# A change to a kernel

A Trainium2 kernel in Tile. Each change is traced through the code before it is run; then its result is given, and at the end why.

## The inputs

From the reference program:

~~~python
D_MODEL = 1024
BATCH = 1
SEQ = 256
DEPTH = 1
HEAD_DIM = 64
MOBA_HEADS = 8
DSA_HEADS = 8
N_HEADS = MOBA_HEADS + DSA_HEADS
MIX_WIDTH = N_HEADS * HEAD_DIM
MOBA_WIDTH = MOBA_HEADS * HEAD_DIM
DSA_WIDTH = DSA_HEADS * HEAD_DIM
MOBA_BLOCK = 256
MOBA_TOPK = 3
IDX_HEADS = 4
IDX_DIM = 64
DSA_TOPK_MAX = 256
N_BUCKETS = 32
MAX_DISTANCE = 4096
PEER_HEADS = 8
PEER_NKEYS = 128
PEER_EXPERTS = PEER_NKEYS * PEER_NKEYS
PEER_DKEY = 256
PEER_TOPK = 16
Q_CHUNK = 128
T_CHUNK = 128
EPS = 1e-6
PROJ_SIZES = (MOBA_WIDTH, MOBA_WIDTH, MOBA_WIDTH, DSA_WIDTH, DSA_WIDTH, DSA_WIDTH,
              IDX_HEADS * IDX_DIM, IDX_DIM, IDX_HEADS)
PROJ_WIDTH = 3 * MOBA_WIDTH + 3 * DSA_WIDTH + IDX_HEADS * IDX_DIM + IDX_DIM + IDX_HEADS
kernel_name = 'hybrid_moba_dsa_peer_adaln'
_drawn_inputs = setup_inputs
def setup_inputs(seed: int = 0) -> dict:
    key = jax.random.key(seed)
    ks = jax.random.split(key, 14)
    f32 = jnp.float32
    nrm = lambda k, shape, s: jax.random.normal(k, shape, f32) * s
    return {
        'x': nrm(ks[0], (BATCH, SEQ, D_MODEL), 1.0),
        'c': nrm(ks[1], (BATCH, D_MODEL), 1.0),
        'w_ada': nrm(ks[2], (DEPTH, D_MODEL, 6 * D_MODEL), 0.5 * D_MODEL ** -0.5),
        'b_ada': nrm(ks[3], (DEPTH, 6 * D_MODEL), 0.02),
        'norm_attn': 1.0 + nrm(ks[4], (DEPTH, D_MODEL), 0.02),
        'norm_ffn': 1.0 + nrm(ks[5], (DEPTH, D_MODEL), 0.02),
        'w_in': nrm(ks[6], (DEPTH, D_MODEL, PROJ_WIDTH), D_MODEL ** -0.5),
        'w_out': nrm(ks[7], (DEPTH, MIX_WIDTH, D_MODEL), MIX_WIDTH ** -0.5),
        'rel_bias': nrm(ks[8], (N_HEADS, N_BUCKETS), 0.5),
        'peer_wq': nrm(ks[9], (DEPTH, D_MODEL, PEER_HEADS * PEER_DKEY), D_MODEL ** -0.5),
        'peer_subkeys': nrm(ks[10], (DEPTH, PEER_HEADS, 2, PEER_NKEYS, PEER_DKEY // 2), (PEER_DKEY // 2) ** -0.5),
        'peer_u': nrm(ks[11], (DEPTH, PEER_EXPERTS, D_MODEL), D_MODEL ** -0.5),
        'peer_v': nrm(ks[12], (DEPTH, PEER_EXPERTS, D_MODEL), PEER_HEADS ** -0.5),
        'norm_final': 1.0 + nrm(ks[13], (D_MODEL,), 0.02),
    }
def setup_inputs(seed=0):
    import zlib
    import numpy as np
    out = dict(_drawn_inputs(seed))
    spreads = {}
    factors = {'b_ada': 3.368, 'norm_attn': 6.521, 'norm_ffn': 6.376, 'norm_final': 2.739}
    for name, (base, spread) in spreads.items():
        noise = np.random.default_rng([zlib.crc32(name.encode()), seed]).standard_normal(out[name].shape)
        drawn = base * np.exp(spread * noise) if base else spread * noise
        out[name] = __import__('jax').numpy.asarray(drawn.astype(out[name].dtype))
    for name, factor in factors.items():
        out[name] = (out[name] * factor).astype(out[name].dtype)
    return out
~~~

## The kernel

This version passes the check below.

~~~python
from contextlib import ExitStack
import concourse.bass as bass
import concourse.tile as tile
from concourse import mybir
from concourse._compat import with_exitstack
FT = mybir.dt.float32
FR = mybir.dt.float32r
HT = mybir.dt.float16
BF = mybir.dt.bfloat16
U32 = mybir.dt.uint32
AF = mybir.ActivationFunctionType
OP = mybir.AluOpType
AX = mybir.AxisListType
T = 256
D = 1024
NK = 128
EPS = 1e-6
NEG = -1.0e30
SENT = -3.0e38
GSCALE = 32768.0
BUCKET_START = [0, 1, 2, 3, 4, 5, 6, 7, 8, 9, 10, 11, 12, 13, 14, 15, 16, 23, 32, 46, 64, 91, 128, 182]
CAND_N = [16 // (a + 1) for a in range(16)]
CAND_OFF = [sum(CAND_N[:a]) for a in range(16)]
NCAND = sum(CAND_N)
W_AT = {(1, 0): 6, (1, 1): 4, (0, 0): 0, (0, 1): 0}
W0BUFS = 12
XL_DVE = [1, 0, 1, 0, 1, 0, 1, 0]
@with_exitstack
def hybrid_kernel(ctx, tc, io, out, dbg=None):
    nc = tc.nc
    dbg = dbg or {}
    PS = bass.MemoryType.PSUM
    def pool(name, bufs=1, stack=ctx, **kw):
        return stack.enter_context(tc.tile_pool(name=name, bufs=bufs, **kw))
    cst = pool("cst")
    st = pool("st")
    hx = pool("hx")
    psum = pool("psum", space=PS)
    def bank(tag, bufs=1):
        return psum.tile([128, 512], FT, tag=tag, name=tag, bufs=bufs)
    def bank_a():
        return bank("pa", 2)
    def bank_b():
        return bank("pb", 2)
    pf_stack = ctx.enter_context(ExitStack())
    pf = pool("pf", stack=pf_stack)
    EARLY = 4
    seq = [io["wqk"][3 + k] for k in range(EARLY)]
    seq += [io["wv"][0, k] for k in range(4)]
    seq += [io["wqk"][k] for k in range(3 + EARLY, 11)]
    seq += [io["wqk"][k] for k in range(3)]
    seq += [io["wv"][1, k] for k in range(4)]
    seq += [io["wqk"][k] for k in range(11, 19)]
    seq += [io["wo"][k] for k in range(8)]
    seq += [io["wq"][k] for k in range(16)]
    N_PRE = len(seq)
    seq += [io["U"][k] for k in range(NK)]
    N_U = len(seq)
    seq += [io["V"][:, k, :] for k in range(NK)]
    at = {"load": 0, "split": 0, "use": 0}
    raws, parts = {}, {}
    def raw_tile():
        return st.tile([128, 1024], FT, tag="raw", name="raw", bufs=4)
    def load_next():
        k = at["load"]
        raws[k] = raw_tile()
        nc.sync.dma_start(raws[k], seq[k])
        at["load"] += 1
    def lo_engine(k):
        if k >= N_U:
            return nc.vector
        if k >= N_PRE:
            return nc.vector if k - N_PRE >= 36 and k % 5 == 0 else nc.gpsimd
        return nc.vector if k % 8 == 7 else nc.gpsimd
    def split(raw, lo_eng, pl=None, bufs=3):
        pl = pl or st
        hi = pl.tile([128, 1024], FR, tag="hi", name="hi", bufs=bufs)
        nc.scalar.activation(hi, raw, AF.Copy)
        lo = pl.tile([128, 1024], FR, tag="lo", name="lo", bufs=bufs)
        lo_eng.tensor_tensor(lo, raw, hi[:].bitcast(FT), op=OP.subtract)
        return hi, lo
    def ahead(nload, nsplit):
        while at["load"] < min(at["use"] + nload, len(seq)):
            load_next()
        while at["split"] < min(at["use"] + nsplit, len(seq)):
            k = at["split"]
            parts[k] = split(raws.pop(k), lo_engine(k))
            at["split"] += 1
    def take():
        ahead(5, 3)
        at["use"] += 1
        return parts.pop(at["use"] - 1)
    def mm3(ps, lh, ll, rh, rl, first, last):
        nc.tensor.matmul(ps, lh, rh, start=first, stop=False)
        nc.tensor.matmul(ps, lh, rl, start=False, stop=False)
        nc.tensor.matmul(ps, ll, rh, start=False, stop=last)
    small = cst.tile([128, 72], FT, name="small")
    nc.sync.dma_start(small, io["small"])
    cT, bada = small[:, 0:8], small[:, 8:56]
    nat, nff = small[:, 56:64], small[:, 64:72]
    oh = pf.tile([32, 256], FT, name="oh")
    nc.sync.dma_start(oh, io["onehot"])
    rbT = pf.tile([32, 16], FT, name="rbT")
    nc.sync.dma_start(rbT, io["rbT"])
    start = ctx.enter_context(ExitStack())
    start.enter_context(tc.manual_schedule())
    w0_stack = ctx.enter_context(ExitStack())
    w0 = pool("w0", stack=w0_stack)
    xT = hx.tile([128, 8, T], FT, name="xT")
    def ada_load(part, c):
        w = pf.tile([128, 1024], FT, tag="wada", name="wada", bufs=2)
        nc.sync.dma_start(w, io["w_ada"][c * 128:(c + 1) * 128, part * 1024:(part + 1) * 1024])
        return w
    nc.sync.dma_start(xT[:, 0:4, :], io["xT"][:, 0:4, :])
    nc.sync.dma_start(xT[:, 4:8, :], io["xT"][:, 4:8, :])
    first_w = {}
    for part, half in ((1, 0), (1, 1), (0, 0), (0, 1)):
        for c in range(8):
            if c == W_AT[part, half]:
                load_next()
            w = first_w[part, half, c] = w0.tile([128, 512], FT, tag="wada", name="wada", bufs=W0BUFS)
            col = part * 1024 + half * 512
            nc.sync.dma_start(w, io["w_ada"][c * 128:(c + 1) * 128, col:col + 512])
    sc = cst.tile([128, 8], FT, name="sc")
    tc.keep_in_program_order(nc.scalar.preload_act_table_set("natural_log_exp_and_others"))
    nc.scalar.activation(sc, cT, AF.Exp, scale=-1.0)
    nc.vector.tensor_scalar(sc, sc, 1.0, None, op0=OP.add)
    nc.vector.reciprocal(sc, sc)
    nc.vector.tensor_tensor(sc, sc, cT, op=OP.mult)
    jp = pf.tile([128, 128], FT, name="jp")
    nc.gpsimd.iota(jp, pattern=[[1, 128]], base=0, channel_multiplier=-1,
                   allow_small_or_imprecise_dtypes=True)
    ident = cst.tile([128, 128], FT, name="ident")
    nc.vector.tensor_scalar(ident, jp, 0.0, None, op0=OP.is_equal)
    ones = cst.tile([128, 128], FT, name="ones")
    nc.vector.memset(ones, 1.0)
    epsc = cst.tile([128, 1], FT, name="epsc")
    nc.vector.memset(epsc, EPS)
    offs = cst.tile([128, 2, 16], BF, name="offs")
    for a in range(16):
        nc.gpsimd.memset(offs[:, 0, a:a + 1], float(CAND_OFF[a]))
        nc.gpsimd.memset(offs[:, 1, a:a + 1], float(CAND_OFF[a] - (CAND_OFF[a - 1] if a else 0)))
    iota = cst.tile([128, 128], HT, name="iota")
    nc.gpsimd.iota(iota, pattern=[[1, 128]], base=0, channel_multiplier=0, allow_small_or_imprecise_dtypes=True)
    iotab = cst.tile([128, 16], BF, name="iotab")
    nc.gpsimd.iota(iotab, pattern=[[1, 16]], base=0, channel_multiplier=0, allow_small_or_imprecise_dtypes=True)
    mod = cst.tile([128, 48], FT, name="mod")
    amul = cst.tile([128, 2, 8], FT, name="amul")
    def rsqrt_steps(ps, m, y, t, scale):
        nc.vector.tensor_scalar(m, ps, scale, EPS, op0=OP.mult, op1=OP.add)
        nc.scalar.activation(t, ps, AF.Ln, bias=epsc, scale=scale)
        nc.scalar.activation(y, t, AF.Exp, scale=-0.5)
        yield None
        nc.vector.scalar_tensor_tensor(t, m, -0.5, y, op0=OP.mult, op1=OP.mult)
        nc.vector.tensor_tensor(t, t, y, op=OP.mult)
        nc.vector.scalar_tensor_tensor(y, t, 1.5, y, op0=OP.add, op1=OP.mult)
        yield y
    def rows_rsqrt_steps(ps, n):
        r3 = [pf.tile([128, T], FT, tag="r3", name="r3", bufs=4) for _ in range(3)]
        return rsqrt_steps(ps[:, :T], *r3, 1.0 / n)
    def rows_rsqrt(ps, n):
        return list(rows_rsqrt_steps(ps, n))[1]
    def ada_step(acc, w, c):
        if c == 0:
            nc.vector.tensor_scalar(acc, w, sc[:, c:c + 1], None, op0=OP.mult)
        else:
            nc.vector.scalar_tensor_tensor(acc, w, sc[:, c:c + 1], acc, op0=OP.mult, op1=OP.add)
    def acc_tile():
        return pf.tile([128, 1024], FT, tag="acc", name="acc", bufs=2)
    def ada_sum(part):
        acc = acc_tile()
        for c in range(8):
            ada_step(acc, ada_load(part, c), c)
        return acc
    def ada_half(part, acc, half):
        p = bank("c1" if half else "c2")
        for q in range(4):
            nc.tensor.transpose(p[:, q * 128:(q + 1) * 128], acc[:, (half * 4 + q) * 128:(half * 4 + q + 1) * 128], ident)
        s = slice(part * 8 + half * 4, part * 8 + half * 4 + 4)
        nc.vector.tensor_reduce(mod[:, s], p.rearrange("p (q k) -> p q k", q=4), axis=AX.X, op=OP.add)
        nc.vector.tensor_tensor(mod[:, s], mod[:, s], bada[:, s], op=OP.add)
    def ada_cols(part, acc):
        for half in range(2):
            ada_half(part, acc, half)
    def square_sum(ms, x, c):
        sq = pf.tile([128, T], FT, tag="sq", name="sq", bufs=2)
        nc.scalar.activation(sq, x[:, c, :], AF.Square)
        nc.tensor.matmul(ms[:, :T], ones, sq, start=(c == 0), stop=(c == 7))
    def scaled(xa, rstd, which):
        for c in range(8):
            nc.vector.scalar_tensor_tensor(xa[:, c, :], xT[:, c, :], amul[:, which, c:c + 1], rstd, op0=OP.mult, op1=OP.mult)
            yield c
    def shifted(xa, c, part, hi, lo):
        sh = mod[:, part * 8 + c:part * 8 + c + 1]
        nc.scalar.activation(hi[:, c, :], xa[:, c, :], AF.Identity, bias=sh)
        nc.vector.scalar_tensor_tensor(lo[:, c, :], xa[:, c, :], sh, hi[:, c, :].bitcast(FT), op0=OP.add, op1=OP.subtract)
    def h_tiles():
        return (hx.tile([128, 8, T], FR, tag="hh", name="hh"), hx.tile([128, 8, T], FR, tag="hl", name="hl"))
    def busy(n):
        p = bank_b()
        for _ in range(n):
            nc.tensor.matmul(p[:, :128], ident, ones, start=True, stop=True)
    fps = bank("c2")
    nc.tensor.matmul(fps[:16, :256], rbT, oh, start=True, stop=True)
    fr = pf.tile([16, 384], FT, name="fr")
    nc.gpsimd.memset(fr, NEG)
    nc.scalar.activation(fr[:, :256], fps[:16, :256], AF.Copy)
    xa = pf.tile([128, 8, T], FT, tag="yl", name="xa")
    xh = pf.tile([128, 8, T], FR, tag="yh", name="xh")
    xl = w0.tile([128, 8, T], FR, name="xl")
    acc1, acc0 = acc_tile(), acc_tile()
    ms = bank("c0")
    shr = cst.tile([128, 8, 2], FR, name="shr")
    cols = cst.tile([128, EARLY], FT, name="cols")
    early_w = []
    hh, hl = h_tiles()
    def ada_first(part, half, c):
        ada_step((acc1 if part else acc0)[:, half * 512:half * 512 + 512], first_w[part, half, c], c)
    def early_split():
        k = len(early_w)
        early_w.append(split(raws.pop(k), lo_engine(k), w0, EARLY))
        at["split"] += 1
        at["use"] += 1
    def early_mm(k, half):
        hi, lo = early_w[k]
        for c in range(half * 4, half * 4 + 4):
            w = slice(c * 128, c * 128 + 128)
            mm3(early_ps[k][:, :T], hi[:, w], lo[:, w], xh[:, c, :], xl[:, c, :], c == 0, c == 7)
    def early_shift(k, half):
        hi, lo = early_w[k]
        for c in range(half * 4, half * 4 + 4):
            for j, wt in enumerate((hi, lo)):
                nc.tensor.matmul(early_ps[k][:, T:T + 2], wt[:, c * 128:c * 128 + 128], shr[:, c, :],
                                 start=(c == 0 and j == 0), stop=(c == 7 and j == 1))
    def xa_half(half):
        s = slice(half * 4, half * 4 + 4)
        m = slice(8 + half * 4, 12 + half * 4)
        nc.vector.scalar_tensor_tensor(amul[:, 0, s], mod[:, m], 1.0, nat[:, s], op0=OP.add, op1=OP.mult)
        for c in range(half * 4, half * 4 + 4):
            nc.vector.scalar_tensor_tensor(xa[:, c, :], xT[:, c, :], amul[:, 0, c:c + 1], rstd, op0=OP.mult, op1=OP.mult)
            nc.scalar.activation(xh[:, c, :], xa[:, c, :], AF.Copy)
            (nc.vector if XL_DVE[c] else nc.gpsimd).tensor_tensor(xl[:, c, :], xa[:, c, :], xh[:, c, :].bitcast(FT), op=OP.subtract)
    def sh_half(half):
        s = slice(half * 4, half * 4 + 4)
        nc.scalar.activation(shr[:, s, 0], mod[:, s], AF.Copy)
        nc.vector.tensor_tensor(shr[:, s, 1], mod[:, s], shr[:, s, 0].bitcast(FT), op=OP.subtract)
        for c in range(half * 4, half * 4 + 4):
            shifted(xa, c, 0, hh, hl)
    for c in range(8):
        square_sum(ms, xT, c)
    for c in range(4):
        ada_first(1, 0, c)
    rs = rows_rsqrt_steps(ms, D)
    next(rs)
    ada_first(1, 0, 4)
    rstd = next(rs)
    for c in range(5, 8):
        ada_first(1, 0, c)
    early_split()
    ada_half(1, acc1, 0)
    xa_half(0)
    for c in range(8):
        ada_first(1, 1, c)
    early_ps = [bank_b(), bank_b(), bank("c3"), bank("c0")]
    early_mm(0, 0)
    early_split()
    early_mm(1, 0)
    ada_half(1, acc1, 1)
    xa_half(1)
    early_mm(0, 1)
    early_mm(1, 1)
    for k in (2, 3):
        early_split()
        early_mm(k, 0)
        early_mm(k, 1)
    for c in range(8):
        ada_first(0, 0, c)
    ada_half(0, acc0, 0)
    sh_half(0)
    for k in range(EARLY):
        early_shift(k, 0)
    ahead(5, 2)
    for c in range(8):
        ada_first(0, 1, c)
    ada_half(0, acc0, 1)
    sh_half(1)
    for k in range(EARLY):
        early_shift(k, 1)
        nc.vector.tensor_reduce(cols[:, k:k + 1], early_ps[k][:, T:T + 2], axis=AX.X, op=OP.add)
    start.close()
    w0_stack.close()
    at_stack = ctx.enter_context(ExitStack())
    pa = pool("pa", stack=at_stack)
    dp = pool("dp", stack=at_stack, space=bass.MemoryType.DRAM)
    frd = dp.tile([16, 384], FT, name="frd")
    nc.sync.dma_start(frd, fr)
    bias = pa.tile([128, 16, T], FT, name="bias")
    fa = frd[:]
    for g in range(2):
        nc.sync.dma_start(bias[:, 8 * g:8 * g + 8, :],
                          bass.AP(tensor=fa.tensor, offset=fa.offset + 8 * g * 384, ap=[[1, 128], [384, 8], [1, T]]))
    def rev(ap):
        return ap.rearrange("p (g n) -> p g n", g=2)[:, :, ::-1]
    def evacuate(dst, ps, back, shift=None):
        src = rev(ps[:, :T]) if back else ps[:, :T].rearrange("p (g n) -> p g n", g=2)
        dst = dst.rearrange("p (g n) -> p g n", g=2)
        if shift is None:
            nc.scalar.activation(dst, src, AF.Copy)
        else:
            nc.scalar.activation(dst, src, AF.Identity, bias=shift)
    def proj(dst, back=False):
        hi, lo = take()
        ps = bank_a()
        for c in range(8):
            w = slice(c * 128, c * 128 + 128)
            mm3(ps[:, :T], hi[:, w], lo[:, w], hh[:, c, :], hl[:, c, :], c == 0, c == 7)
        evacuate(dst, ps, back)
    v = pa.tile([128, 2, 1024], FT, tag="v", name="v")
    yh = pf.tile([128, 8, T], FR, tag="yh", name="yh")
    yl = pf.tile([128, 8, T], FR, tag="yl", name="yl")
    smask = pa.tile([128, 384], FT, name="smask")
    SPANS = ((0, 256), (256, 128))
    def vproj(g):
        pv = [bank_a() for _ in range(2)]
        for k in range(4):
            hi, lo = take()
            for c2 in range(2):
                c = 2 * k + c2
                w = slice(c2 * 512, c2 * 512 + 512)
                for tt in range(2):
                    ts = slice(tt * 128, tt * 128 + 128)
                    mm3(pv[tt], hh[:, c, ts], hl[:, c, ts], hi[:, w], lo[:, w], c == 0, c == 7)
        for tt in range(2):
            nc.scalar.activation(v[:, tt, g * 512:(g + 1) * 512], pv[tt], AF.Copy)
    def queries(i):
        qT = pa.tile([128, T], FT, tag="qT", name="qT", bufs=3)
        kT = pa.tile([128, T], FT, tag="kT", name="kT", bufs=3)
        if 2 * i < EARLY:
            for k, dst in ((2 * i, qT), (2 * i + 1, kT)):
                evacuate(dst, early_ps[k], not k % 2, cols[:, k:k + 1])
        else:
            proj(qT, back=True)
            proj(kT)
        return qT, kT
    def softmax(i, qT, kT):
        out = []
        for hh2 in range(2):
            head = 2 * i + hh2
            r = slice(hh2 * 64, hh2 * 64 + 64)
            ps = bank_b()
            nc.tensor.matmul(ps[:, 0:256], qT[r, 128:256], kT[r, :], start=True, stop=True)
            nc.tensor.matmul(ps[:, 256:384], qT[r, 0:128], kT[r, 0:128], start=True, stop=True)
            s = pa.tile([128, 384], FT, tag="s", name="s", bufs=2)
            nc.vector.scalar_tensor_tensor(s[:, 0:256], ps[:, 0:256], 0.125, bias[:, head, :], op0=OP.mult, op1=OP.add)
            nc.vector.scalar_tensor_tensor(s[:, 256:384], ps[:, 256:384], 0.125, bias[:, head, 128:256],
                                           op0=OP.mult, op1=OP.add)
            if i >= 4:
                nc.vector.tensor_tensor(s, s, smask, op=OP.add)
            mx = pa.tile([128, 8], FT, tag="mx", name="mx", bufs=4)
            p = pa.tile([128, 384], FT, tag="p", name="p", bufs=5)
            for k, (a, n) in enumerate(SPANS):
                nc.vector.tensor_reduce(mx[:, k:k + 1], s[:, a:a + n], axis=AX.X, op=OP.max, negate=True)
                nc.scalar.activation(p[:, a:a + n], s[:, a:a + n], AF.Exp, bias=mx[:, k:k + 1], accum_out=mx[:, 2 + k:3 + k])
            nc.vector.reciprocal(mx[:, 4:6], mx[:, 2:4])
            for k, (a, n) in enumerate(SPANS):
                nc.vector.tensor_scalar(p[:, a:a + n], p[:, a:a + n], mx[:, 4 + k:5 + k], None, op0=OP.mult)
            out.append(p)
        return out
    def values(i, ps2):
        py = bank("c3")
        for hh2, p in enumerate(ps2):
            r = slice(hh2 * 64, hh2 * 64 + 64)
            pt = bank("c0" if hh2 == 0 else "c2")
            nc.tensor.transpose(pt[:, 0:128], p[:, 256:384], ident)
            nc.tensor.transpose(pt[:, 128:256], p[:, 0:128], ident)
            nc.tensor.transpose(pt[:, 256:384], p[:, 128:256], ident)
            pT = pa.tile([128, 384], FT, tag="pT", name="pT", bufs=2)
            nc.scalar.activation(pT, pt[:, :384], AF.Copy)
            hs = slice((2 * i + hh2) * 64, (2 * i + hh2) * 64 + 64)
            nc.tensor.matmul(py[r, 0:256], v[:, 0, hs], rev(pT[:, 0:256]), start=True, stop=False)
            nc.tensor.matmul(py[r, 128:256], v[:, 1, hs], pT[:, 383:255:-1], start=False, stop=True)
        nc.scalar.activation(yh[:, i, :], py[:, :T], AF.Copy)
        nc.vector.tensor_tensor(yl[:, i, :], py[:, :T], yh[:, i, :].bitcast(FT), op=OP.subtract)
    IX = {}
    def indexer():
        iq = [pa.tile([128, T], FT, name=f"iq{i}") for i in range(2)]
        for i in range(2):
            proj(iq[i], back=True)
        ik = pa.tile([128, T], FT, name="ik")
        proj(ik)
        IX.update(iq=iq, ik=ik)
    def indexer_norm():
        iq, ik = IX["iq"], IX["ik"]
        raw = pa.tile([128, 32], FT, name="iwraw")
        nc.sync.dma_start(raw, io["wiw"])
        wh = pa.tile([128, 32], FR, name="iwh")
        nc.scalar.activation(wh, raw, AF.Copy)
        wl = pa.tile([128, 32], FR, name="iwl")
        nc.vector.tensor_tensor(wl, raw, wh[:].bitcast(FT), op=OP.subtract)
        pw = bank_a()
        for c in range(8):
            w = slice(c * 4, c * 4 + 4)
            mm3(pw[:4, :T], wh[:, w], wl[:, w], hh[:, c, :], hl[:, c, :], c == 0, c == 7)
        iwT = pa.tile([4, T], FT, name="iwT")
        nc.scalar.activation(iwT.rearrange("p (g n) -> p g n", g=2), rev(pw[:4, :T]), AF.Copy, scale=0.5)
        IX["iwT"] = iwT
        sq = pf.tile([128, T], FT, tag="sq", name="sq", bufs=2)
        nc.scalar.activation(sq, ik, AF.Square)
        pm = bank("c1")
        nc.tensor.matmul(pm[:, :T], ones[:64, :], sq[:64, :], start=True, stop=True)
        nc.vector.tensor_tensor(ik, ik, rows_rsqrt(pm, 64), op=OP.mult)
    def indexer_top():
        iq, ik, iwT = IX["iq"], IX["ik"], IX["iwT"]
        pw2 = bank_a()
        for tt in range(2):
            nc.tensor.transpose(pw2[:, tt * 4:tt * 4 + 4], iwT[:, tt * 128:tt * 128 + 128], ident[:4, :4])
        iw = pa.tile([128, 8], FT, name="iw")
        nc.vector.tensor_copy(iw, pw2[:, :8])
        work = [pa.tile([128, 384], FT, name=f"wk{i}") for i in range(2)]
        nc.gpsimd.memset(work[0], 0.0)
        for (a, n), base in zip(SPANS, (255, 127)):
            nc.gpsimd.affine_select(work[0][:, a:a + n], work[0][:, a:a + n], pattern=[[-1, n]],
                                    compare_op=OP.is_ge, fill=SENT, base=base, channel_multiplier=-1)
        for h in range(4):
            ps = bank_b()
            r = slice((h % 2) * 64, (h % 2) * 64 + 64)
            nc.tensor.matmul(ps[:, 0:256], iq[h // 2][r, 128:256], ik[r, :], start=True, stop=True)
            nc.tensor.matmul(ps[:, 256:384], iq[h // 2][r, 0:128], ik[r, 0:128], start=True, stop=True)
            rel = pa.tile([128, 384], FT, tag="rel", name="rel", bufs=1)
            nc.scalar.activation(rel, ps[:, :384], AF.Relu)
            src, dst = work[h % 2], work[(h + 1) % 2]
            for (a, n), tt in zip(SPANS, (1, 0)):
                nc.vector.scalar_tensor_tensor(dst[:, a:a + n], rel[:, a:a + n], iw[:, tt * 4 + h:tt * 4 + h + 1],
                                               src[:, a:a + n], op0=OP.mult, op1=OP.add)
        cur = work[0]
        for rnd in range(8):
            m8 = pa.tile([128, 2, 8], FT, tag="m8", name="m8", bufs=2)
            nxt = work[(rnd + 1) % 2]
            for k, (a, n) in enumerate(SPANS):
                nc.vector.max(m8[:, k, :], cur[:, a:a + n])
                nc.vector.match_replace(nxt[:, a:a + n], m8[:, k, :], cur[:, a:a + n], SENT)
            cur = nxt
        nc.vector.tensor_scalar(smask, cur, SENT, NEG, op0=OP.not_equal, op1=OP.mult)
    QK, P = {}, {}
    def A(i):
        QK[i] = queries(i)
    def S(i):
        P[i] = softmax(i, *QK.pop(i))
    def B(i):
        values(i, P.pop(i))
    A(0); A(1)
    vproj(0)
    S(0)
    g1 = ada_sum(2)
    A(2); S(1); B(0); A(3); S(2); B(1)
    indexer()
    S(3); B(2)
    indexer_norm()
    ada_cols(2, g1)
    vproj(1)
    B(3)
    indexer_top()
    A(4); A(5); S(4)
    sc2 = ada_sum(4)
    A(6); S(5); B(4)
    A(7); S(6); B(5)
    ada_cols(4, sc2)
    S(7); B(6)
    nc.vector.scalar_tensor_tensor(amul[:, 1, :], mod[:, 32:40], 1.0, nff, op0=OP.add, op1=OP.mult)
    B(7)
    ms = bank("c0")
    for db in range(8):
        if db == 1:
            sh2 = ada_sum(3)
        if db == 6:
            ada_cols(3, sh2)
        hi, lo = take()
        ps = bank_a()
        for c in range(8):
            w = slice(c * 128, c * 128 + 128)
            mm3(ps[:, :T], hi[:, w], lo[:, w], yh[:, c, :], yl[:, c, :], c == 0, c == 7)
        nc.vector.scalar_tensor_tensor(xT[:, db, :], ps[:, :T], mod[:, 16 + db:17 + db], xT[:, db, :],
                                       op0=OP.mult, op1=OP.add)
        if db:
            square_sum(ms, xT, db - 1)
    square_sum(ms, xT, 7)
    subT = pa.tile([128, 16, NK], FT, tag="v", name="subT")
    nc.sync.dma_start(subT, io["subT"])
    xa = pf.tile([128, 8, T], FT, tag="yl", name="xa")
    hh, hl = h_tiles()
    for c in scaled(xa, rows_rsqrt(ms, D), 1):
        shifted(xa, c, 3, hh, hl)
    rt_stack = ctx.enter_context(ExitStack())
    rt = pool("rt", stack=rt_stack, side="right")
    def top16(x, vals, idx):
        nc.vector.max(vals[:, 0:8], x)
        nc.vector.max_index(idx[:, 0:8], vals[:, 0:8], x)
        nc.vector.match_replace(x, vals[:, 0:8], x, SENT)
        nc.vector.max(vals[:, 8:16], x)
        nc.vector.max_index(idx[:, 8:16], vals[:, 8:16], x)
    sv = rt.tile([128, 2, 16, 16], FT, name="sv")
    si = rt.tile([128, 2, 16, 16], U32, name="si")
    def scores(hp, qT):
        ps = bank_b()
        for tt in range(2):
            nc.tensor.matmul(ps[:, tt * 128:(tt + 1) * 128], qT[:, tt * 128:tt * 128 + 128], subT[:, hp, :],
                             start=True, stop=True)
        s = rt.tile([128, 2, NK], FT, tag="sk", name="sk", bufs=4)
        nc.scalar.activation(s.rearrange("p a n -> p (a n)"), ps[:, :T], AF.Copy)
        for tt in range(2):
            top16(s[:, tt, :], sv[:, tt, hp, :], si[:, tt, hp, :])
    def pq_tile():
        return pa.tile([128, T], FT, tag="qT", name="pq", bufs=3)
    ahead(5, 2)
    two = [take(), take()]
    pss = [bank_a(), bank_a()]
    for c in range(8):
        w = slice(c * 128, c * 128 + 128)
        for (hi, lo), ps in zip(two, pss):
            mm3(ps[:, :T], hi[:, w], lo[:, w], hh[:, c, :], hl[:, c, :], c == 0, c == 7)
    pq = []
    for ps in pss:
        pq.append(pq_tile())
        nc.scalar.activation(pq[-1], ps[:, :T], AF.Copy)
    for hp in range(16):
        if hp < 14:
            pq.append(pq_tile())
            proj(pq[-1])
        scores(hp, pq.pop(0))
    at_stack.close()
    pf_stack.close()
    i1T = cst.tile([128, T], FT, name="i1T")
    i2T = cst.tile([128, T], FT, name="i2T")
    ghT = cst.tile([128, T], FT, name="ghT")
    glT = cst.tile([128, T], FT, name="glT")
    sides = []
    def route(tt):
        cand = rt.tile([128, 8, NCAND], FT, tag="cand", name="cand")
        sif = rt.tile([128, 16, 16], FT, tag="sif", name="sif")
        cv = rt.tile([128, 8, 16], FT, tag="cv", name="cv")
        cp = rt.tile([128, 8, 16], U32, tag="cp", name="cp")
        svh = sv[:, tt].rearrange("p (h q) k -> p h q k", q=2)
        def cands():
            for a in range(8):
                n = CAND_N[a]
                nc.vector.tensor_tensor(cand[:, :, CAND_OFF[a]:CAND_OFF[a] + n], svh[:, :, 1, 0:n],
                                        svh[:, :, 0, a:a + 1].to_broadcast([128, 8, n]), op=OP.add)
            nc.vector.tensor_tensor(cand[:, :, CAND_OFF[8]:NCAND], svh[:, :, 0, 8:16],
                                    svh[:, :, 1, 0:1].to_broadcast([128, 8, 8]), op=OP.add)
            nc.vector.tensor_copy(sif, si[:, tt])
        sides.append((cands, 2.2))
        for h in range(8):
            sides.append((lambda h=h: top16(cand[:, h, :], cv[:, h, :], cp[:, h, :]), 0.8))
        def gates():
            e = rt.tile([128, 8, 16], FT, tag="e", name="e")
            z = rt.tile([128, 8], FT, tag="z", name="z")
            nc.vector.tensor_tensor(e, cv, cv[:, :, 0:1].to_broadcast([128, 8, 16]), op=OP.subtract)
            nc.scalar.activation(e, e, AF.Exp)
            nc.vector.tensor_reduce(z, e, axis=AX.X, op=OP.add)
            nc.vector.reciprocal(z, z)
            nc.vector.scalar_tensor_tensor(e, e, GSCALE, z[:, :, None].to_broadcast([128, 8, 16]), op0=OP.mult, op1=OP.mult)
            st8["e"] = e
        sides.append((gates, 1.0))
        st8 = {}
        def gatesT():
            p = bank("c0")
            nc.tensor.transpose(p[:, :128], st8["e"].rearrange("p h k -> p (h k)"), ident)
            ts = slice(tt * 128, tt * 128 + 128)
            g16 = rt.tile([128, 128], HT, tag="g16", name="g16")
            nc.vector.tensor_copy(g16, p[:, :128])
            nc.vector.tensor_copy(ghT[:, ts], g16)
            nc.vector.tensor_tensor(glT[:, ts], p[:, :128], ghT[:, ts], op=OP.subtract)
        def big(name):
            return rt.tile([128, 8, 16, 16], BF, tag="big", name=name, bufs=2)
        def bk(x):
            return x[:, :, :, None].to_broadcast([128, 8, 16, 16])
        def ba(x):
            return x[:, :, None, :].to_broadcast([128, 8, 16, 16])
        def dec0():
            sih = sif.rearrange("p (h q) k -> p h q k", q=2)
            c = rt.tile([128, 8, 16], BF, tag="cb", name="cb")
            nc.vector.tensor_copy(c, cp)
            d0 = rt.tile([128, 8, 16], BF, tag="d0", name="d0")
            nc.vector.tensor_copy(d0[:, :, 0:1], sih[:, :, 0, 0:1])
            nc.vector.tensor_tensor(d0[:, :, 1:16], sih[:, :, 0, 1:16], sih[:, :, 0, 0:15], op=OP.subtract)
            x1 = rt.tile([128, 8, 16], BF, tag="x1", name="x1")
            nc.vector.tensor_copy(x1, sih[:, :, 1, :])
            st8.update(c=c, d0=d0, x1=x1)
        def dec1():
            st8["ge"] = ge = big("ge")
            nc.vector.tensor_tensor(ge, bk(st8["c"]), offs[:, 0, None, None, :].to_broadcast([128, 8, 16, 16]), op=OP.is_ge)
        def red(name, m):
            r = rt.tile([128, 8, 16], FT, tag=name, name=name)
            nc.vector.tensor_reduce(r, m, axis=AX.X, op=OP.add)
            return r
        def dec2():
            m = big("m")
            nc.vector.tensor_tensor(m, st8["ge"], ba(st8["d0"]), op=OP.mult)
            st8["i1"] = red("i1", m)
        def dec3():
            m = big("m")
            nc.vector.tensor_tensor(m, st8["ge"], offs[:, 1, None, None, :].to_broadcast([128, 8, 16, 16]), op=OP.mult)
            o = red("o", m)
            b = rt.tile([128, 8, 16], BF, tag="b", name="b")
            nc.vector.tensor_tensor(b, st8["c"], o, op=OP.subtract)
            st8["b"] = b
        def dec4():
            eq = big("eq")
            nc.vector.tensor_tensor(eq, bk(st8["b"]), iotab[:, None, None, :16].to_broadcast([128, 8, 16, 16]), op=OP.is_equal)
            m = big("m")
            nc.vector.tensor_tensor(m, eq, ba(st8["x1"]), op=OP.mult)
            st8["i2"] = red("i2", m)
        def dec5():
            ts = slice(tt * 128, tt * 128 + 128)
            for nm, dst in (("i1", i1T), ("i2", i2T)):
                p = bank("c0")
                nc.tensor.transpose(p[:, :128], st8[nm].rearrange("p h k -> p (h k)"), ident)
                nc.vector.tensor_copy(dst[:, ts], p[:, :128])
        sides.extend([(dec0, 0.6), (dec1, 2.5), (gatesT, 0.6), (dec2, 4.0), (dec3, 4.2), (dec4, 6.5), (None, 3.0), (dec5, 0.5)])
    route(0)
    route(1)
    SPL = 96
    sa_pool = pool("sa")
    storeA = sa_pool.tile([128, SPL, T], FT, name="storeA")
    sb_pool = None
    ph_stack = ctx.enter_context(ExitStack())
    ph = pool("phu", stack=ph_stack)
    J0 = 36
    gdone = 0
    spend = 0.0
    def pieces(j0, j1):
        if j0 < SPL:
            yield storeA, j0, j0, min(j1, SPL)
        if j1 > SPL:
            yield storeB, max(j0, SPL) - SPL, max(j0, SPL), j1
    done = 0
    def weights(g, j):
        t0 = 4 * g
        o = ph.tile([128, 3, 4, 128], HT, tag="oh", name="oh", bufs=2)
        w = bank_b()
        for q in range(4):
            t = t0 + q
            nc.vector.tensor_scalar(o[:, 0, q, :], iota, i1T[:, t:t + 1], None, op0=OP.is_equal)
            nc.vector.tensor_scalar(o[:, 1, q, :], iota, i2T[:, t:t + 1], ghT[:, t:t + 1], op0=OP.is_equal, op1=OP.mult)
            nc.vector.tensor_scalar(o[:, 2, q, :], iota, i2T[:, t:t + 1], glT[:, t:t + 1], op0=OP.is_equal, op1=OP.mult)
            qs = slice(q * 128, q * 128 + 128)
            nc.tensor.matmul(w[:, qs], o[:, 0, q, :], o[:, 1, q, :], start=True, stop=False)
            nc.tensor.matmul(w[:, qs], o[:, 0, q, :], o[:, 2, q, :], start=False, stop=True)
        wv = w.rearrange("p (q i) -> p i q", q=4)
        for s, a, lo_, hi_ in pieces(0, j):
            dst = s[:, a:a + hi_ - lo_, t0:t0 + 4]
            nc.vector.scalar_tensor_tensor(dst, wv[:, lo_:hi_, :], 1.0 / GSCALE, dst, op0=OP.mult, op1=OP.mult)
        for s, a, lo_, hi_ in pieces(j, 128):
            nc.scalar.activation(s[:, a:a + hi_ - lo_, t0:t0 + 4], wv[:, lo_:hi_, :], AF.Copy, scale=1.0 / GSCALE)
    def row(j):
        return storeA[:, j, :] if j < SPL else storeB[:, j - SPL, :]
    for j in range(128):
        spend += 2.4
        while sides and sides[0][1] <= spend:
            f, cost = sides.pop(0)
            spend -= cost
            if f:
                f()
        if j == J0:
            assert not sides
            rt_stack.close()
            sb_pool = pool("sb", side="right")
            storeB = sb_pool.tile([128, 128 - SPL, T], FT, name="storeB")
        while gdone < 64 and gdone < (j - J0 + 1) * 64 / (120 - J0):
            weights(gdone, j)
            gdone += 1
            done = 4 * gdone
        hi, lo = take()
        ps = bank_a()
        for c in range(8):
            w = slice(c * 128, c * 128 + 128)
            mm3(ps[:, :T], hi[:, w], lo[:, w], hh[:, c, :], hl[:, c, :], c == 0, c == 7)
        r = row(j)
        if done < T:
            nc.scalar.activation(r[:, done:], ps[:, done:T], AF.Gelu)
        if done:
            gt = ph.tile([128, T], FT, tag="gt", name="gt", bufs=2)
            nc.scalar.activation(gt[:, :done], ps[:, :done], AF.Gelu)
            nc.vector.tensor_tensor(r[:, :done], gt[:, :done], r[:, :done], op=OP.mult)
    ph_stack.close()
    ph = pool("phv", reuse_waits="tile")
    tc.keep_in_program_order(nc.scalar.preload_act_table_set("natural_log_exp_and_others"))
    acc = [bank(f"c{i}") for i in range(4)]
    x2 = hx.tile([128, 2, D], FT, tag="hh", name="x2")
    rows = hx.tile([128, 2, D], FT, tag="hl", name="rows")
    tail = []
    for j in range(128):
        r = row(j)
        wh = ph.tile([128, T], FR, tag="wh", name="wh", bufs=3)
        wl = ph.tile([128, T], FR, tag="wl", name="wl", bufs=3)
        nc.scalar.activation(wh, r, AF.Copy)
        nc.vector.tensor_tensor(wl, r, wh[:].bitcast(FT), op=OP.subtract)
        hi, lo = take()
        def vmm(tt, half, j=j, wh=wh, wl=wl, hi=hi, lo=lo):
            ts = slice(tt * 128, tt * 128 + 128)
            w = slice(half * 512, half * 512 + 512)
            mm3(acc[tt * 2 + half], wh[:, ts], wl[:, ts], hi[:, w], lo[:, w], j == 0, j == 127)
        if j < 125:
            for k in range(4):
                vmm(k // 2, k % 2)
        else:
            tail.append(vmm)
        if j in (5, 7):
            for tt in (j // 2 - 2,):
                for half in range(2):
                    p = bank_a()
                    for q in range(4):
                        nc.tensor.transpose(p[:, q * 128:(q + 1) * 128], xT[:, half * 4 + q, tt * 128:tt * 128 + 128], ident)
                    nc.scalar.activation(x2[:, tt, half * 512:half * 512 + 512], p, AF.Copy)
        if 4 <= j < 12:
            c = j - 4
            w = raw_tile()
            nc.sync.dma_start(w, io["w_ada"][c * 128:(c + 1) * 128, 5 * 1024:6 * 1024])
            if c == 0:
                nc.vector.tensor_scalar(rows[:, 0, :], w, sc[:, 0:1], None, op0=OP.mult)
            else:
                nc.vector.scalar_tensor_tensor(rows[:, 0, :], w, sc[:, c:c + 1], rows[:, 0, :], op0=OP.mult, op1=OP.add)
        if j == 12:
            b5 = raw_tile()[0:1, :]
            nc.sync.dma_start(b5, io["b_ada"][:, 5 * 1024:6 * 1024])
            nc.vector.tensor_tensor(rows[0:1, 0, :], rows[0:1, 0, :], b5, op=OP.add)
            for half in range(2):
                p = bank_a()
                nc.tensor.matmul(p, ones, rows[:, 0, half * 512:half * 512 + 512], start=True, stop=True)
                nc.scalar.activation(rows[:, 1, half * 512:half * 512 + 512], p, AF.Copy)
            nf = io["norm_final"]
            nc.sync.dma_start(rows[:, 0, :], bass.AP(tensor=nf.tensor, offset=nf.offset, ap=[[0, 128], [1, D]]))
    for k in range(4):
        for vmm in tail:
            vmm(k // 2, k % 2)
    for tt in range(2):
        o = raw_tile()
        sq2 = raw_tile()
        on = st.tile([128, 1024], FT, tag="hi", name="on", bufs=3)
        q = ph.tile([128, 8], FT, tag="q", name="q", bufs=2)
        for half in range(2):
            w = slice(half * 512, half * 512 + 512)
            nc.vector.tensor_tensor(o[:, w], acc[tt * 2 + half], rows[:, 1, w], op=OP.mult)
            nc.vector.tensor_tensor(o[:, w], o[:, w], x2[:, tt, w], op=OP.add)
            nc.scalar.activation(sq2[:, w], o[:, w], AF.Square, accum_out=q[:, half:half + 1])
            (nc.vector if half else nc.gpsimd).tensor_tensor(on[:, w], o[:, w], rows[:, 0, w], op=OP.mult)
        nc.vector.tensor_tensor(q[:, 2:3], q[:, 0:1], q[:, 1:2], op=OP.add)
        rs = list(rsqrt_steps(q[:, 2:3], q[:, 3:4], q[:, 4:5], q[:, 5:6], 1.0 / D))[1]
        for half in range(2):
            w = slice(half * 512, half * 512 + 512)
            if half:
                nc.vector.tensor_scalar(on[:, w], on[:, w], rs, None, op0=OP.mult)
                nc.sync.dma_start(out[tt * 128:tt * 128 + 128, w], on[:, w])
            else:
                nc.scalar.activation(on[:, w], on[:, w], AF.Copy, scale=rs)
                nc.scalar.dma_start(out[tt * 128:tt * 128 + 128, w], on[:, w])
def kernel(**inputs):
    import numpy as np
    import concourse.bacc as bacc
    from concourse.bass_utils import run_bass_kernel_spmd
    arrays = layout(inputs)
    nc = bacc.Bacc("TRN2", target_bir_lowering=False, num_devices=1)
    io = {n: nc.dram_tensor(n, a.shape, mybir.dt.from_np(a.dtype), kind="ExternalInput").ap() for n, a in arrays.items()}
    out = nc.dram_tensor("out_0_dram", (T, D), FT, kind="ExternalOutput").ap()
    with tile.TileContext(nc) as tc:
        hybrid_kernel(tc, io, out)
    r = run_bass_kernel_spmd(nc, [arrays], core_ids=[0])
    return np.asarray(r.results[0]["out_0_dram"]).reshape(1, T, D)
def layout(inputs):
    import numpy as np
    a = {n: np.asarray(v) for n, v in inputs.items()}
    def cols(w, idx):
        return w[:, idx].reshape(8, 128, -1).transpose(1, 0, 2).reshape(128, -1)
    w_in = a["w_in"][0]
    r = np.arange
    qk = [3072 + r(128), 3200 + r(128), np.concatenate([3328 + r(64)] * 2)]
    for base in (0, 1536):
        for i in range(4):
            qk += [base + 128 * i + r(128), base + 512 + 128 * i + r(128)]
    wv = [[cols(w_in[:, b:b + 512], r(512)).reshape(128, 4, 1024)[:, k] for k in range(4)] for b in (1024, 2560)]
    col = lambda v: v.reshape(-1, 128).T
    onehot = np.zeros((32, 256), np.float32)
    for m in range(256):
        onehot[max(b for b, d in enumerate(BUCKET_START) if d <= 255 - m), m] = 1.0
    res = {
        "xT": a["x"][0].T.reshape(8, 128, T).transpose(1, 0, 2),
        "small": np.concatenate([col(a["c"][0]), col(a["b_ada"][0]), col(a["norm_attn"][0]), col(a["norm_ffn"][0])], 1),
        "w_ada": a["w_ada"][0],
        "b_ada": a["b_ada"],
        "norm_final": a["norm_final"],
        "onehot": onehot,
        "rbT": a["rel_bias"].T,
        "wqk": np.stack([cols(w_in, i) for i in qk]),
        "wiw": cols(w_in, 3392 + r(4)),
        "wv": np.stack([np.stack(x) for x in wv]),
        "wo": np.stack([cols(a["w_out"][0], 128 * i + r(128)) for i in range(8)]),
        "wq": np.stack([cols(a["peer_wq"][0], 128 * i + r(128)) for i in range(16)]),
        "subT": a["peer_subkeys"][0].reshape(16, NK, 128).transpose(2, 0, 1),
        "U": a["peer_u"][0].reshape(NK, NK, 8, 128).transpose(1, 3, 2, 0).reshape(NK, 128, 1024),
        "V": a["peer_v"][0].reshape(NK, NK, D),
    }
    return {n: np.ascontiguousarray(v) for n, v in res.items()}
~~~

## The check

Each version is built for the chip and then run in the instruction-level simulator with its race detector on. The run must end, and the outputs must be finite and agree with the reference within bounds. A version can fail by a data race, a semaphore race, a deadlock, NaN or inf, wrong values, a read of memory that it has not written, or a refusal by the build. The simulator fills memory that was never written with NaN and refuses most reads of bytes that still belong to an earlier tile. Tile gives a tile its slot at its first write; tiles of one tag take their slots in the order in which the code first writes them, while other ready work may be reordered; a deadlock over slots is found when the kernel is built.

## Change 1, to the kernel above

~~~diff
--- before.py
+++ after.py
@@ -22,9 +22,13 @@
 CAND_N = [16 // (a + 1) for a in range(16)]
 CAND_OFF = [sum(CAND_N[:a]) for a in range(16)]
 NCAND = sum(CAND_N)
-W_AT = {(1, 0): 6, (1, 1): 4, (0, 0): 0, (0, 1): 0}
-W0BUFS = 12
-XL_DVE = [1, 0, 1, 0, 1, 0, 1, 0]
+W_AT = [(1, 0, 6), (1, 1, 0), (1, 1, 4), (0, 0, 0), (0, 0, 4)]
+W0BUFS = 16
+BUSY0 = 13
+BUSY1 = 10
+BUSY2 = 8
+XL_DVE = [1, 1, 1, 1, 1, 0, 1, 0]
+ADA_PE = {(1, 0): (0, 2, 4), (1, 1): (0, 1, 2, 3), (0, 0): (0, 1), (0, 1): (0, 1)}
 @with_exitstack
 def hybrid_kernel(ctx, tc, io, out, dbg=None):
     nc = tc.nc
@@ -116,11 +120,13 @@
     first_w = {}
     for part, half in ((1, 0), (1, 1), (0, 0), (0, 1)):
         for c in range(8):
-            if c == W_AT[part, half]:
+            if (part, half, c) in W_AT:
                 load_next()
             w = first_w[part, half, c] = w0.tile([128, 512], FT, tag="wada", name="wada", bufs=W0BUFS)
             col = part * 1024 + half * 512
             nc.sync.dma_start(w, io["w_ada"][c * 128:(c + 1) * 128, col:col + 512])
+    ones = cst.tile([128, 128], FT, name="ones")
+    nc.vector.memset(ones, 1.0)
     sc = cst.tile([128, 8], FT, name="sc")
     tc.keep_in_program_order(nc.scalar.preload_act_table_set("natural_log_exp_and_others"))
     nc.scalar.activation(sc, cT, AF.Exp, scale=-1.0)
@@ -132,8 +138,6 @@
                    allow_small_or_imprecise_dtypes=True)
     ident = cst.tile([128, 128], FT, name="ident")
     nc.vector.tensor_scalar(ident, jp, 0.0, None, op0=OP.is_equal)
-    ones = cst.tile([128, 128], FT, name="ones")
-    nc.vector.memset(ones, 1.0)
     epsc = cst.tile([128, 1], FT, name="epsc")
     nc.vector.memset(epsc, EPS)
     offs = cst.tile([128, 2, 16], BF, name="offs")
@@ -160,8 +164,8 @@
         return rsqrt_steps(ps[:, :T], *r3, 1.0 / n)
     def rows_rsqrt(ps, n):
         return list(rows_rsqrt_steps(ps, n))[1]
-    def ada_step(acc, w, c):
-        if c == 0:
+    def ada_step(acc, w, c, first):
+        if first:
             nc.vector.tensor_scalar(acc, w, sc[:, c:c + 1], None, op0=OP.mult)
         else:
             nc.vector.scalar_tensor_tensor(acc, w, sc[:, c:c + 1], acc, op0=OP.mult, op1=OP.add)
@@ -170,7 +174,7 @@
     def ada_sum(part):
         acc = acc_tile()
         for c in range(8):
-            ada_step(acc, ada_load(part, c), c)
+            ada_step(acc, ada_load(part, c), c, c == 0)
         return acc
     def ada_half(part, acc, half):
         p = bank("c1" if half else "c2")
@@ -183,7 +187,7 @@
         for half in range(2):
             ada_half(part, acc, half)
     def square_sum(ms, x, c):
-        sq = pf.tile([128, T], FT, tag="sq", name="sq", bufs=2)
+        sq = pf.tile([128, T], FT, tag="sq", name="sq", bufs=4)
         nc.scalar.activation(sq, x[:, c, :], AF.Square)
         nc.tensor.matmul(ms[:, :T], ones, sq, start=(c == 0), stop=(c == 7))
     def scaled(xa, rstd, which):
@@ -199,23 +203,53 @@
     def busy(n):
         p = bank_b()
         for _ in range(n):
-            nc.tensor.matmul(p[:, :128], ident, ones, start=True, stop=True)
-    fps = bank("c2")
-    nc.tensor.matmul(fps[:16, :256], rbT, oh, start=True, stop=True)
-    fr = pf.tile([16, 384], FT, name="fr")
-    nc.gpsimd.memset(fr, NEG)
-    nc.scalar.activation(fr[:, :256], fps[:16, :256], AF.Copy)
+            nc.tensor.matmul(p[:, :128], ones, ones, start=True, stop=True)
     xa = pf.tile([128, 8, T], FT, tag="yl", name="xa")
     xh = pf.tile([128, 8, T], FR, tag="yh", name="xh")
     xl = w0.tile([128, 8, T], FR, name="xl")
-    acc1, acc0 = acc_tile(), acc_tile()
+    acc0, acc1 = acc_tile(), acc_tile()
     ms = bank("c0")
     shr = cst.tile([128, 8, 2], FR, name="shr")
     cols = cst.tile([128, EARLY], FT, name="cols")
     early_w = []
     hh, hl = h_tiles()
-    def ada_first(part, half, c):
-        ada_step((acc1 if part else acc0)[:, half * 512:half * 512 + 512], first_w[part, half, c], c)
+    v = None
+    def vproj_steps(g):
+        pv = [bank_a() for _ in range(2)]
+        for k in range(4):
+            hi, lo = take()
+            for c2 in range(2):
+                c = 2 * k + c2
+                w = slice(c2 * 512, c2 * 512 + 512)
+                for tt in range(2):
+                    ts = slice(tt * 128, tt * 128 + 128)
+                    mm3(pv[tt], hh[:, c, ts], hl[:, c, ts], hi[:, w], lo[:, w], c == 0, c == 7)
+            yield None
+        for tt in range(2):
+            nc.scalar.activation(v[:, tt, g * 512:(g + 1) * 512], pv[tt], AF.Copy)
+    def ada_dve(part, half, *chunks):
+        for c in chunks:
+            ada_step((acc1 if part else acc0)[:, half * 512:half * 512 + 512], first_w[part, half, c], c,
+                     c == next(i for i in range(8) if i not in ADA_PE[part, half]))
+    def ada_pe(part, half):
+        p = bank("c3" if half else "c2")
+        chunks = ADA_PE[part, half]
+        row = pf.tile([1, 512], FT, tag="row", name="row", bufs=2)
+        for c in chunks:
+            nc.tensor.matmul(p[0:1, :], sc[:, c:c + 1], first_w[part, half, c], start=(c == chunks[0]), stop=(c == chunks[-1]))
+            yield None
+        nc.scalar.activation(row, p[0:1, :], AF.Copy)
+        yield None
+        for q in range(4):
+            w = slice(q * 128, q * 128 + 128)
+            nc.tensor.matmul(p[:, q:q + 1], row[:, w], ones[0:1, 0:1], start=(q == 0), stop=False, skip_group_check=True)
+        yield None
+        for q in range(4):
+            nc.tensor.matmul(p[:, q:q + 1], (acc1 if part else acc0)[:, (half * 4 + q) * 128:(half * 4 + q + 1) * 128],
+                             ones[:, 0:1], start=False, stop=(q == 3), skip_group_check=True)
+        s = slice(part * 8 + half * 4, part * 8 + half * 4 + 4)
+        nc.vector.tensor_tensor(mod[:, s], p[:, 0:4], bada[:, s], op=OP.add)
+        yield None
     def early_split():
         k = len(early_w)
         early_w.append(split(raws.pop(k), lo_engine(k), w0, EARLY))
@@ -236,53 +270,78 @@
         s = slice(half * 4, half * 4 + 4)
         m = slice(8 + half * 4, 12 + half * 4)
         nc.vector.scalar_tensor_tensor(amul[:, 0, s], mod[:, m], 1.0, nat[:, s], op0=OP.add, op1=OP.mult)
+        def low(c):
+            (nc.vector if XL_DVE[c] else nc.gpsimd).tensor_tensor(xl[:, c, :], xa[:, c, :], xh[:, c, :].bitcast(FT), op=OP.subtract)
         for c in range(half * 4, half * 4 + 4):
             nc.vector.scalar_tensor_tensor(xa[:, c, :], xT[:, c, :], amul[:, 0, c:c + 1], rstd, op0=OP.mult, op1=OP.mult)
             nc.scalar.activation(xh[:, c, :], xa[:, c, :], AF.Copy)
-            (nc.vector if XL_DVE[c] else nc.gpsimd).tensor_tensor(xl[:, c, :], xa[:, c, :], xh[:, c, :].bitcast(FT), op=OP.subtract)
+            if c % 4:
+                low(c - 1)
+        low(c)
     def sh_half(half):
         s = slice(half * 4, half * 4 + 4)
         nc.scalar.activation(shr[:, s, 0], mod[:, s], AF.Copy)
         nc.vector.tensor_tensor(shr[:, s, 1], mod[:, s], shr[:, s, 0].bitcast(FT), op=OP.subtract)
         for c in range(half * 4, half * 4 + 4):
             shifted(xa, c, 0, hh, hl)
-    for c in range(8):
+    a10, a11, a00, a01 = ada_pe(1, 0), ada_pe(1, 1), ada_pe(0, 0), ada_pe(0, 1)
+    busy(BUSY0)
+    for c in range(4):
         square_sum(ms, xT, c)
-    for c in range(4):
-        ada_first(1, 0, c)
+    next(a10)
+    for c in range(4, 8):
+        square_sum(ms, xT, c)
+    ada_dve(1, 0, 1, 3)
     rs = rows_rsqrt_steps(ms, D)
     next(rs)
-    ada_first(1, 0, 4)
+    ada_dve(1, 0, 5)
+    next(a10); next(a10); next(a10)
+    fps = bank("c1")
+    nc.tensor.matmul(fps[:16, :256], rbT, oh, start=True, stop=True)
+    fr = pf.tile([16, 384], FT, name="fr")
+    nc.gpsimd.memset(fr, NEG)
+    nc.scalar.activation(fr[:, :256], fps[:16, :256], AF.Copy)
     rstd = next(rs)
-    for c in range(5, 8):
-        ada_first(1, 0, c)
+    ada_dve(1, 0, 6, 7)
+    next(a10)
+    busy(BUSY1)
     early_split()
-    ada_half(1, acc1, 0)
+    next(a10)
+    next(a11)
     xa_half(0)
-    for c in range(8):
-        ada_first(1, 1, c)
-    early_ps = [bank_b(), bank_b(), bank("c3"), bank("c0")]
+    early_ps = [bank_b(), bank_b(), bank("c0"), bank("c1")]
     early_mm(0, 0)
     early_split()
+    next(a11); next(a11)
     early_mm(1, 0)
-    ada_half(1, acc1, 1)
+    next(a11); next(a11); next(a11)
+    busy(BUSY2)
+    ada_dve(1, 1, 4, 5, 6, 7)
+    next(a11)
     xa_half(1)
     early_mm(0, 1)
     early_mm(1, 1)
-    for k in (2, 3):
-        early_split()
-        early_mm(k, 0)
-        early_mm(k, 1)
-    for c in range(8):
-        ada_first(0, 0, c)
-    ada_half(0, acc0, 0)
+    next(a00); next(a00)
+    early_split()
+    early_mm(2, 0)
+    early_mm(2, 1)
+    next(a00); next(a00)
+    ada_dve(0, 0, *range(2, 8))
+    early_split()
+    early_mm(3, 0)
+    early_mm(3, 1)
+    next(a00)
     sh_half(0)
     for k in range(EARLY):
         early_shift(k, 0)
-    ahead(5, 2)
-    for c in range(8):
-        ada_first(0, 1, c)
-    ada_half(0, acc0, 1)
+    next(a01); next(a01)
+    ahead(6, 2)
+    vg = vproj_steps(0)
+    next(vg)
+    next(a01); next(a01)
+    ada_dve(0, 1, *range(2, 8))
+    next(vg)
+    next(a01)
     sh_half(1)
     for k in range(EARLY):
         early_shift(k, 1)
@@ -321,17 +380,8 @@
     smask = pa.tile([128, 384], FT, name="smask")
     SPANS = ((0, 256), (256, 128))
     def vproj(g):
-        pv = [bank_a() for _ in range(2)]
-        for k in range(4):
-            hi, lo = take()
-            for c2 in range(2):
-                c = 2 * k + c2
-                w = slice(c2 * 512, c2 * 512 + 512)
-                for tt in range(2):
-                    ts = slice(tt * 128, tt * 128 + 128)
-                    mm3(pv[tt], hh[:, c, ts], hl[:, c, ts], hi[:, w], lo[:, w], c == 0, c == 7)
-        for tt in range(2):
-            nc.scalar.activation(v[:, tt, g * 512:(g + 1) * 512], pv[tt], AF.Copy)
+        for _ in vproj_steps(g):
+            pass
     def queries(i):
         qT = pa.tile([128, T], FT, tag="qT", name="qT", bufs=3)
         kT = pa.tile([128, T], FT, tag="kT", name="kT", bufs=3)
@@ -404,7 +454,7 @@
         iwT = pa.tile([4, T], FT, name="iwT")
         nc.scalar.activation(iwT.rearrange("p (g n) -> p g n", g=2), rev(pw[:4, :T]), AF.Copy, scale=0.5)
         IX["iwT"] = iwT
-        sq = pf.tile([128, T], FT, tag="sq", name="sq", bufs=2)
+        sq = pf.tile([128, T], FT, tag="sq", name="sq", bufs=4)
         nc.scalar.activation(sq, ik, AF.Square)
         pm = bank("c1")
         nc.tensor.matmul(pm[:, :T], ones[:64, :], sq[:64, :], start=True, stop=True)
@@ -449,7 +499,8 @@
     def B(i):
         values(i, P.pop(i))
     A(0); A(1)
-    vproj(0)
+    for _ in vg:
+        pass
     S(0)
     g1 = ada_sum(2)
     A(2); S(1); B(0); A(3); S(2); B(1)
~~~

### Trace

1. Hunks in order.
 - Constants: `W_AT` becomes a list of five load points, `W0BUFS` goes from 12 to 16, `BUSY0/1/2` are new, and `XL_DVE` and `ADA_PE` move work between engines.
 - `ones` is written earlier (tag `ones`, pool `cst`).
 - `ada_step` takes `first`; `ada_sum` passes `c == 0`.
 - Tag `sq` goes to 4 buffers at both sites.
 - `busy` multiplies `ones` by `ones` into a `bank_b()` tile (tag `pb`, 2 banks).
 - `fps` moves from `c2` to `c1` and later in the code.
 - `vproj_steps`, `ada_dve` and `ada_pe` are new (banks `pa`, `c2`, `c3`; tag `row`).
 - `xa_half` delays each `xl` by one chunk.
 - The start sequence is rewritten, with three `busy` calls; `early_ps` uses `pb`, `pb`, `c0`, `c1`.
 - The generator `vg` starts in the start section and finishes after `A(1)`.

2. Load points. The w0 tiles are numbered 0 to 31 in the order (1,0), (1,1), (0,0), (0,1). Raws 0 to 4 are loaded before tiles 6, 8, 12, 16 and 20. Does the fifth raw, with `bufs=4`, lock up? It needs raw 0's slot, freed by `split` 0 (ScalarE and GpSimd). Split 0 follows the (1,0) work, which reads tiles 0 to 7. Tiles 0 to 15 fit in 16 slots with no wait. Tile 16 needs a freed slot, such as tile 0's, freed by the first `next(a10)`. Nothing ahead of split 0 needs a tile numbered 16 or higher, so the sync queue moves on.

3. Weight stream. After four `early_split` calls, `use` = 4, `split` = 4, `load` = 5. `ahead(6, 2)` loads 5 to 9 and splits 4 and 5. Raws 8 and 9 take the slots of raws 4 and 5, both split in that same call. The first `take` splits 6 and returns 4; the second splits 7 into `hi` slot 0, whose part 4 was used by the matmuls of `k` = 0. Items 4 to 7 are `wv[0, 0..3]`, and `A(0)` and `A(1)` take nothing since `2 * i < EARLY`. The order of use holds.

4. Generator `vg`. Trips `k` = 0 and 1 read `hh` and `hl` chunks 0 to 3, written by `sh_half(0)` before the first `next(vg)`. Trips 2 and 3 run after `sh_half(1)`. The store into `v` follows `v = pa.tile(...)`, and the closure sees that value. Both `pa` banks stay held meanwhile, and no other `bank_a()` comes between. This closes.

5. `ada_pe` step counts. `a10` has 3 chunks, then row copy, row matmuls and the final step: 6 steps. The calls are 1 + 3 + 1 + 1 = 6. `a11` has 4 + 3 = 7, called 1 + 2 + 3 + 1 = 7. `a00` and `a01` have 5 each, called 2 + 2 + 1. Each `ada_dve` set is the complement of its `ADA_PE` set: (1,0) gets 1, 3, 5, 6, 7; (1,1) gets 4 to 7; the others 2 to 7. The `first` flag falls on 1, 4, 2, 2, each the first chunk that DVE handles.

6. Accumulation in `p`. Do the four columns lose sums? The row copy has read `p[0:1, :]` before the transposing matmuls. `start=(q == 0)` clears the bits of the whole bank on all four quadrants, as the PSUM page of the Trainium skill describes, so columns 1 to 3 find clear bits and overwrite. The second loop finds set bits and adds `acc` summed over partitions by `ones[:, 0:1]`. Every partition of columns 0 to 3 is written before `mod` reads them. Shapes are legal: the stationary operand is [1, 128] against [1, 1], then [128, 128] against [128, 1].

7. Single-bank tags. `c2`: `a10`, then `a00`. `c3`: `a11`, then `a01`. `c1`: `fps`, read by the copy into `fr`, then `early_ps[3]`. `c0`: `ms`, read by the Ln and the multiply-add at the first `next(rs)`, then `early_ps[2]`. Each earlier tile has its last reader in the code ahead of the next tile's first write. `early_ps[2]` and `early_ps[3]` are released by `A(1)`, before later users of `c0` and `c1`. No loop here.

8. Tag `pb`, 2 banks. First writes in code order:
 - `busy(BUSY0)`: tile b0, 13 matmuls, never read.
 - `busy(BUSY1)`: tile b1, 10 matmuls, never read.
 - `early_mm(0, 0)`: e0 = `early_ps[0]`, which takes a bank freed by b0 or b1.
 - `early_mm(1, 0)`: e1 = `early_ps[1]`, which takes the other.
 - `busy(BUSY2)`: tile b2, 8 matmuls.

 Can b2 get a bank? Both are now held by e0 and e1. e0 is still to be accessed by `early_mm(0, 1)`, `early_shift(0, 0)`, `early_shift(0, 1)`, the `tensor_reduce` into `cols`, and `evacuate(dst, early_ps[k], ...)` in `A(0)`. e1 has the same list with index 1. A slot comes free only after all accessors of its tile.

9. Could b2 be put off until `A(0)`? The section runs under `start.enter_context(tc.manual_schedule())`, entered before these lines and left by `start.close()` after the last `early_shift`. By its name the section keeps the code's order; its definition is not among the printed lines. With TensorE in that order, the 8 matmuls of `busy(BUSY2)` stand ahead of `early_mm(0, 1)` and `early_mm(1, 1)`. They wait for a bank; the bank waits for e0 or e1 to be finished; those tiles wait for TensorE instructions behind the blocked ones. That is a cycle. The 16-buffer `wada` ring is different: there the waiting queue is sync and the releasing readers are on other engines. Here the waiter and some of the needed releasers (`early_mm`, `early_shift`) are both on TensorE.

10. Does the earlier code show the same pattern? `busy` is defined there but never called, and its `early_ps` are the only `pb` tiles in the section. The third `busy` call is therefore a new fifth `pb` tile while two live ones fill the tag. Calls one and two close: each of their banks is done as soon as its matmuls end, before `early_mm(0, 0)`.

11. Space in the start section, in KiB per partition: `cst` about 6, `st` 40, `hx` 24, `pf` about 47 (with `row` 4 and `sq` 4), `w0` 72 (32 + 8 + 16 + 16). About 189, below the 208 usable. The later attention stage grows only by the 6 in `pf`; with `pa` near 54 and `rt` near 23 it stays near 194. No refusal for space.

12. `xa_half`: `low(c - 1)` runs for `c % 4` of 1, 2, 3, and `low(c)` after the loop covers the last chunk; all four `xl` chunks exist before `early_mm` uses them. `ones` is written before the first `busy`. Both close.

13. Weighing. Arithmetic, step counts, the weight stream and space all hold. The one fault is the tile of `busy(BUSY2)`: under program order no bank of `pb` can be freed for it, on any timing. The only escape is a scheduler that moves those matmuls behind the whole start section, which a manual schedule speaks against. The expected outcome is a deadlock over slots found when the kernel is built.

Verdict before the run: it deadlocks (chance of passing: 6 in 100).

### Result

The version deadlocked.

~~~text
DeadlockException: Deadlock detected!
Tile pb_364 (needed by I-365, InstMatmult from kernel.py::206) is waiting for a slot of tag 'pb' (without tag= or offset=, a tile's tag is its name) of pool 'psum' (bufs=2); all of that tag's slots are held by pb_324, pb_325.
Tile raw_543 (needed by I-544, InstDMACopy from kernel.py::71) is waiting for a slot of tag 'raw' (without tag= or offset=, a tile's tag is its name) of pool 'st' (bufs=4); all of that tag's slots are held by raw_112, raw_122, raw_132, raw_541.
Tile wada_754 (needed by I-755, InstDMACopy from kernel.py::116) is waiting for a slot of tag 'wada' (without tag= or offset=, a tile's tag is its name) of pool 'pf' (bufs=2); all of that tag's slots are held by wada_748, wada_751.
If the tiles on a line above must be live at the same time, raise bufs= for their tag or give some of them another tag.
  line 816, in kernel: with tile.TileContext(nc) as tc:
~~~

## Trying a fix

Steps 8 to 10 found it: pb_364 is the tile of `busy(BUSY2)`, and pb_324 and pb_325 are `early_ps[0]` and `early_ps[1]`. The raw and wada lines likely follow from it. The filler needs a bank outside `pb`; `pa` is idle until `vg`.

~~~diff
--- before.py
+++ after.py
@@ -202,5 +202,5 @@
         return (hx.tile([128, 8, T], FR, tag="hh", name="hh"), hx.tile([128, 8, T], FR, tag="hl", name="hl"))
     def busy(n):
-        p = bank_b()
+        p = bank_a()
         for _ in range(n):
             nc.tensor.matmul(p[:, :128], ones, ones, start=True, stop=True)
~~~

In the start section `pb` now holds only the two early tiles. Tag `pa` gets three filler tiles, each free once its matmuls end, then the two accumulators of `vg`, which stay live together until after `A(1)` with no `bank_a()` between. PSUM size is unchanged. The remaining risk is a fault in the untested row sums of `ada_pe` or in the long `w0` and `raw` queues, whose orders recount without a cycle. Chance of passing: 88 in 100.

The patched version passed the check.

The pass confirms the cause and shows the three filler calls and the two `vg` accumulators fitting tag `pa`; the version was not run on a chip. The patch cures the fault for the check and keeps all three `busy` counts, with no wait across engines given up. For the filler of `busy(BUSY2)` alone the code shows another place: `c2` is free between the last read of `a10`'s tile and the first `next(a00)`.

## Why change 1 failed

The deciding rule comes from the message: a new tile of a tag waits while all slots of that tag are held by tiles still live. That the new tile is never read does not exempt it. The kernel before the change defined `busy` but never called it, so `early_ps` had the only `pb` tiles of the start section.

On a chip. The build stops while the instructions are being ordered, so no program exists and nothing reaches a chip.

The trace in hindsight. The outcome and its cause were reached in steps 8 and 9. The message confirms that the 8 matmuls were not moved past the evacuation in `A(0)`.

Step 9 rested on a guess: the definition of `manual_schedule` is not printed, and order was read from its name. The result fits that reading. The raw ring of step 2 appears in the message, but likely only as a knock-on: two raws had been split by `busy(BUSY2)`. The pass of the patched version supports the closings on banks, step counts, weight stream and space. No second fault showed.

To carry over. When a call that allocates a tile is added between the first write and last use of other tiles of its tag, count the live tiles against `bufs`, even if the new tile's result is never read. Going over `bufs` only makes the new tile wait; it deadlocks when, as here under `manual_schedule`, every release needs an instruction that is held in order behind the waiting one.
